# A change to a kernel

A Trainium2 kernel in raw Bass. Each change is traced through the code before it is run; then its result is given, and at the end why.

## The inputs

From the reference program:

~~~python
D_MODEL = 1024
BATCH = 1
SEQ = 512
DEPTH = 1
GRID_W = 64
CTX_LEN = 256
NA_HEADS = 8
NA_HEAD_DIM = 64
NA_WIDTH = NA_HEADS * NA_HEAD_DIM
NA_KH = 8
NA_KW = 16
NA_QB_W = 16
NA_KB_W = NA_QB_W + NA_KW
NA_NCB = GRID_W // NA_QB_W
HG_HEADS = 4
HG_DK = 128
HG_WIDTH = HG_HEADS * HG_DK
HG_CHUNK = 64
MIX_WIDTH = NA_WIDTH + HG_WIDTH
IN_COLS = 3 * NA_WIDTH + 5 * HG_WIDTH
PEER_HEADS = 8
PEER_NKEYS = 128
PEER_EXPERTS = PEER_NKEYS * PEER_NKEYS
PEER_TOPK = 16
PEER_DQ = 256
PEER_BLOCK = 128
N_MOD = 6
EPS = 1e-6
SB_HEADS = 8
SB_HEAD_DIM = 64
SB_WIDTH = SB_HEADS * SB_HEAD_DIM
MLA_HEADS = 8
MLA_NOPE_DIM = 64
MLA_ROPE_DIM = 32
MLA_V_DIM = 64
MLA_Q_RANK = 384
MLA_KV_RANK = 256
MLA_WIDTH = MLA_HEADS * MLA_V_DIM
MLA_QK_DIM = MLA_NOPE_DIM + MLA_ROPE_DIM
Q_BLOCK = 128
ROPE_BASE = 10000.0
SPLITS = (SB_WIDTH, SB_WIDTH, SB_WIDTH, SB_WIDTH,
          MLA_Q_RANK, MLA_KV_RANK, MLA_ROPE_DIM, MLA_WIDTH,
          D_MODEL, D_MODEL)
IN_WIDTH = int(sum(SPLITS))
def setup_inputs(seed=0):
    out = dict(first_inputs(seed))
    for name, value in second_inputs(seed + 1).items():
        if name != "x":
            out[name + "_2"] = value
    return out
def setup_inputs(seed=0):
    import zlib
    import numpy as np
    out = dict(_drawn_inputs(seed))
    spreads = {}
    factors = {'ctx': 2.833,
     'b_mod': 5.407,
     'norm1': 5.118,
     'norm2': 3.796,
     'na_rpb': 8.0,
     'hg_lb': 5.201,
     'hg_norm': 6.613,
     'b_ada_2': 8.0,
     'norm_gain_2': 8.0,
     'q_norm_gain_2': 8.0,
     'w_uq_2': 6.682,
     'kv_norm_gain_2': 8.0,
     'w_ukv_2': 3.224,
     'w_branch_b_2': 3.332,
     'final_norm_gain_2': 2.773}
    for name, (base, spread) in spreads.items():
        noise = np.random.default_rng([zlib.crc32(name.encode()), seed]).standard_normal(out[name].shape)
        drawn = base * np.exp(spread * noise) if base else spread * noise
        out[name] = jnp.asarray(drawn.astype(out[name].dtype))
    for name, factor in factors.items():
        out[name] = (out[name] * factor).astype(out[name].dtype)
    return out
~~~

## The kernel

This version passes the check below. Parts that the changes do not touch are left out, as marked.

~~~python
from contextlib import ExitStack
import numpy as np
import concourse.bass as bass
from concourse import mybir
F32 = mybir.dt.float32
F32R = mybir.dt.float32r
U32 = mybir.dt.uint32
BF16 = mybir.dt.bfloat16
I32 = mybir.dt.int32
ALU = mybir.AluOpType
ACT = mybir.ActivationFunctionType
AX = mybir.AxisListType
P = 128
D = 1024
T = 512
C = 256
# ... lines 17 to 20 left out
HG = 4
# ... lines 22 to 24 left out
NKEYS, TOPK, PH = 128, 16, 8
# ... lines 26 to 31 left out
_COLS = [("c", 8), ("c_ctx", 8), ("c_2", 8), ("b_mod", 48), ("norm1", 8), ("norm2", 8), ("norm_f", 8),
         ("b_ada_2", 24), ("norm_gain_2", 8), ("q_norm_gain_2", 3), ("kv_norm_gain_2", 2),
         ("final_norm_gain_2", 8), ("hg_norm", 4), ("hg_lb", 16)]
# ... lines 35 to 40 left out
def col(k, name, a=0, b=None):
    start, count = COL[name]
    return k.cols[:, start + a:start + (count if b is None else b)]
# ... lines 44 to 64 left out
    def link(ins):
        k.links += 1
        ins.then_inc(k.linked, 1)
        eng.wait_ge(k.linked, k.links)
    return link
def phase_project(k):
    nc, ps = k.nc, k.ps
    with ExitStack() as ctx:
# ... lines 73 to 87 left out
        ctxT = tiles(flat(k.mixT)[:, 0:2048], C)
        spare = tiles(flat(k.mixT)[:, 0:2048], PIECE1)
        c_row, sig = flat(k.mixT)[:, 2048:3072], tiles(flat(k.mixT)[:, 3072:4096], 512)
        row_gate = flat(k.mixT)[:, 3072:4096]
        c_row_2 = flat(k.hgate)[:, 0:1024]
        late_w, vnat = tiles(flat(k.xT)[:, 0:2048], D), tiles(flat(k.xT)[:, 2048:4096], 512)
        sufc = flat(k.xT)[:, 2048:4096].rearrange("p (d h t) -> p d h t", d=2, h=HG)
        pred_f = flat(k.xT)[:, 0:14 * P]
        rx, rc = k.ic[:, 0, :], k.ic[:, 1, 0:C]
        squares = [tiles(flat(k.kT)[:, 0:2048], T), tiles(flat(k.raws)[:, 0:2048], T), tiles(flat(k.kT)[:, 0:2048], C)]
        mod_rows = flat(k.hgate)
        mod_w = [[k.vw[:]], [tiles(k.u_first[:], CHUNK), k.hq[:]], [k.fx[0][:], k.fx[1][:]], [k.ix[:], k.qT[:]]]
# ... lines 100 to 117 left out
        dests = {"in0": lambda n: k.qT[:, n, :], "in1": lambda n: k.kT[:, n, 0:T], "in3": lambda n: k.hq[:, n, :],
                 "in4": lambda n: k.fx[0][:, n, :], "in5": lambda n: k.fx[1][:, n, :], "in7": lambda n: k.hgate[:, n, :]}
# ... lines 120 to 223 left out
        def _(dve):
            link = chain(dve, k)
            dve.wait_ge(load_cols, 16)
            lb0, lb1 = col(k, "hg_lb", 0, 8), col(k, "hg_lb", 8, 16)
# ... lines 228 to 231 left out
            dve.tensor_tensor(sc[:, :, 0], col(k, "c"), sgc[:, 0:8], ALU.mult).then_inc(silu_c, 1)
            dve.tensor_tensor(sc[:, :, 1], col(k, "c_ctx"), sgc[:, 8:16], ALU.mult).then_inc(silu_c, 1)
            dve.wait_ge(lb_exp, 1)
            link(dve.tensor_tensor(lbt[:, 2, :], lbt[:, 0, :], lbt[:, 1, :], ALU.add))
            link(dve.reciprocal(lbt[:, 3, :], lbt[:, 2, :]))
            link(dve.tensor_tensor(lbt[:, 0, :], lbt[:, 0, :], lbt[:, 3, :], ALU.mult))
            link(dve.tensor_scalar(lbt[:, 1, :], lbt[:, 0, :], -1.0, 1.0, ALU.mult, ALU.add))
            for h in range(2):
                dve.wait_ge(squared, h + 1)
                dve.tensor_reduce((rx, row_gate[:, 0:T])[h], squares[h].rearrange("p k t -> p t k"), AX.X, ALU.add).then_inc(gathered, 1)
            dve.wait_ge(squared, 3)
            dve.tensor_reduce(rc, squares[2].rearrange("p k t -> p t k"), AX.X, ALU.add).then_inc(gathered, 1)
# ... lines 244 to 246 left out
            link(dve.reciprocal(rx, rx))
# ... lines 248 to 252 left out
            link(dve.reciprocal(rc, rc))
# ... lines 254 to 256 left out
            b16 = col(k, "b_mod", 0, 16).unsqueeze(2).to_broadcast([P, 16, 2])
            link(dve.tensor_tensor(m1[:], ps[:, 7, 0:32].rearrange("p (j s) -> p j s", s=2), b16, ALU.add))
            g8 = col(k, "norm1").unsqueeze(2).to_broadcast([P, 8, 2])
# ... lines 260 to 285 left out
            def forget_gates(d):
                dve.wait_ge(evac, done_by[at[f"in{4 + d}"] + 3])
                for h in range(HG):
# ... lines 289 to 293 left out
            def context_scan(d):
# ... lines 295 to 299 left out
                for h in range(HG):
# ... lines 301 to 312 left out
            for p in range(NP):
# ... lines 314 to 320 left out
                if p == NP - 2:
# ... lines 322 to 324 left out
                    dve.tensor_tensor(k.mod[:, 16:48], late[:, 0:LATE_MODS], col(k, "b_mod", 16, 48), ALU.add)
                    dve.tensor_tensor(k.ada[:], late[:, LATE_MODS:LATE], col(k, "b_ada_2"), ALU.add)
# ... lines 327 to 336 left out
        def _(act):
# ... lines 338 to 344 left out
            for h in range(2):
                act.wait_ge(load_x[h], 16)
                act.activation(squares[h], k.xT[:, 4 * h:4 * h + 4, :], ACT.Square).then_inc(squared, 1)
            act.wait_ge(load_c, 16)
            act.wait_ge(gathered, 1)
            act.activation(squares[2], ctxT, ACT.Square).then_inc(squared, 1)
# ... lines 351 to 457 left out
def recurrent_steps():
    steps = [("ctx", d, 0) for d in range(2)]
    for unit in range(HG):
# ... lines 461 to 464 left out
def phase_mix(k):
    nc, ps = k.nc, k.ps
# ... lines 467 to 472 left out
    HP = 2
# ... lines 474 to 478 left out
    with ExitStack() as ctx:
# ... lines 480 to 485 left out
        state = sb("ctx_state", [P, 2, HG, P])
        suf = sb("suf", [P, HP, T])
        A = sb("A_diag", [P, HP * TILES, P])
        pred, toep, mask = k.pred, k.toep, k.mask
        first = k.raws[:].rearrange("p r c -> p (r c)")
        aoff = first[:, 0:12 * P].rearrange("p (h i t) -> p h i t", h=HP, i=6)
        pT = first[:, 12 * P:12 * P + 2 * T].rearrange("p (i t) -> p i t", i=2)
        kk, qd, kd = sb("kk", [P, HP, T]), sb("qd", [P, 2, HP, T]), sb("kd", [P, 2, HP, T])
# ... lines 494 to 496 left out
        exped, recip, normed = k.sem("na_exp"), k.sem("na_recip"), k.sem("na_normed")
# ... lines 498 to 503 left out
        av, squares, norm_mm = k.sem("av_done"), k.sem("hg_squares"), k.sem("hg_norm_mm")
        rooted, rin, hg_out = k.sem("hg_rooted"), k.sem("hg_root_in"), k.sem("hg_out")
# ... lines 506 to 515 left out
        def heads(unit):
            return slice(HP * (unit // 2), HP * (unit // 2) + HP)
# ... lines 518 to 520 left out
        def totals(pre, s, d):
# ... lines 522 to 524 left out
            return [x[:, :, at:at + 1].to_broadcast([P, HP * T // (2 * m), m]) for x in (a, b)]
# ... lines 526 to 534 left out
        def _(pool):
            for unit in range(HG):
# ... lines 537 to 565 left out
        def _(pe):
# ... lines 567 to 577 left out
            def turn(i):
                pe.wait_ge(normed, i + 1)
# ... lines 580 to 584 left out
            def values(i):
                h, c = items[i]
                pair = i // 2
                pe.wait_ge(turned_sb, i + 1)
                if i % 2 == 0 and pair:
                    pe.wait_ge(stored, pair)
# ... lines 591 to 596 left out
            def context(d):
                if d:
                    pe.wait_ge(turned_c_sb, 1)
                for i in range(2 * HG):
# ... lines 601 to 605 left out
                for h in range(HG):
# ... lines 607 to 610 left out
            def level(unit, s):
                d, H = unit % 2, HP * (unit // 2)
                if s == 0:
# ... lines 614 to 616 left out
                    elif unit % 2 == 0:
                        pe.wait_ge(rin, HP * (unit // 2))
                    q, key, x = k.hq, kk, H
# ... lines 620 to 623 left out
                if s <= LEV:
                    for h in range(HP):
# ... lines 626 to 633 left out
                elif s == 8:
                    pe.wait_ge(level_cp, n_cp(unit, LEV, 0))
                    for h in range(HP):
# ... lines 637 to 641 left out
                else:
                    pe.wait_ge(level_cp, n_cp(unit, LEV, 1))
                    pe.wait_ge(off_cp, 2 * unit + 1)
                    for h in range(HP):
# ... lines 646 to 650 left out
            def read_out(unit):
                d, H = unit % 2, HP * (unit // 2)
# ... lines 653 to 657 left out
                elif d == 0:
                    pe.wait_ge(hg_out, HP * (unit // 2))
                for h in range(HP):
# ... lines 661 to 673 left out
                    last.then_inc(av, 1)
            def norms(pair):
                for h in range(HP):
                    pe.wait_ge(squares, HP * pair + h + 1)
                    pe.matmul(ps[:, 4 + h, :], k.ones[:], k.mixT[:, 4 + HP * pair + h, :], start=True,
# ... lines 679 to 696 left out
        def _(act):
            def copies(unit, s):
# ... lines 699 to 701 left out
                if s == 8:
                    if unit:
                        act.wait_ge(av, HP * unit)
# ... lines 705 to 709 left out
            def squared(pair):
                for h in range(HP):
                    act.wait_ge(av, 2 * HP * pair + HP + h + 1)
                    act.activation(k.mixT[:, 4 + HP * pair + h, :], ps[:, 6 + h, :], ACT.Square).then_inc(squares, 1)
            def roots(pair):
                for h in range(HP):
                    act.wait_ge(rin, HP * pair + h + 1)
                    root = k.hq[:, HP * pair + h, :]
                    act.activation(root, root, ACT.Sqrt).then_inc(rooted, 1)
            for n in range(SLOTS_N):
# ... lines 720 to 723 left out
                if 0 <= n - 1 < N:
                    act.wait_ge(recip, n)
                    act.activation(s_sb[:, (n - 1) % 3, :], s_sb[:, (n - 1) % 3, :], ACT.Copy,
                                   scale=sums[:, n - 1, 1:2]).then_inc(normed, 1)
# ... lines 728 to 750 left out
                if 0 <= n - 3 < N and (n - 3) % 2:
                    pair = (n - 3) // 2
                    hp, c = divmod(pair, NCB)
                    act.wait_ge(summed, 2 * pair + 2)
                    act.activation(k.mixT[:, hp, :].rearrange("p (r c l) -> p c r l", r=ROWS, c=NCB)[:, c],
                                   ps[:, 3, 0:P].rearrange("p (r l) -> p r l", r=ROWS),
                                   ACT.Copy).then_inc(stored, 1)
        @block.vector
        def _(dve):
            link = chain(dve, k)
            def item(n):
                h, c = items[n]
                dve.wait_ge(table, variant[c] + 1)
                dve.wait_ge(scored, n + 1)
                if n >= 3:
                    dve.wait_ge(turned, n - 2)
                dve.tensor_tensor_reduce(
                    s_sb[:, n % 3, 0:WIN].rearrange("p (r x) -> p r x", r=ROWS),
                    ps[:, n % 2, 0:WIN].rearrange("p (r x) -> p r x", r=ROWS), bias[:, variant[c], :, h, :],
                    1.0, LOWEST, ALU.add, ALU.max, mx[:, n, 0:1]).then_inc(maxed, 1)
                dve.tensor_tensor_reduce(s_sb[:, n % 3, WIN:512], ps[:, n % 2, WIN:512], k.zeros[:, 0:C], 1.0, LOWEST,
                                         ALU.add, ALU.max, mx[:, n, 1:2]).then_inc(maxed, 1)
                dve.wait_ge(maxed, 2 * n + 2)
                dve.tensor_reduce(mx[:, n, 2:3], mx[:, n, 0:2], AX.X, ALU.max, negate=True).then_inc(nmax, 1)
            def inverse(i):
                dve.wait_ge(exped, i + 1)
                dve.reciprocal(sums[:, i, 1:2], sums[:, i, 0:1]).then_inc(recip, 1)
            def copied(unit, s):
                d = unit % 2
                for h in range(HP):
                    dve.wait_ge(level_mm, n_mm(unit, s, h))
                    src = ps[:, 4 + h, :].rearrange("p (i t) -> p i t", t=P)
                    dst = A[:, TILES * h:TILES * (h + 1), :]
                    if s == 0:
                        if unit and h == 0:
                            dve.wait_ge(av, HP * unit)
                        ins = dve.tensor_tensor(dst, src, k.ident[:].unsqueeze(1).to_broadcast([P, TILES, P]), ALU.mult)
                    else:
                        dve.wait_ge(level_cp, n_cp(unit, s - 1, h))
                        ins = dve.copy_predicated(
                            dst, pred[:, d, s - 1, :].unsqueeze(1).to_broadcast([P, TILES, P]), src)
                    ins.then_inc(level_cp, 1)
            def q_free(unit, s):
                m = 10 * unit + s - 1
                if m < 2:
                    return
                if s >= 3:
                    dve.wait_ge(level_mm, n_mm(unit, s - 2))
                elif s == 2:
                    dve.wait_ge(av, HP * unit)
                else:
                    dve.wait_ge(level_mm, n_mm(unit - 1, 9))
            def level(unit, s):
                d, H = unit % 2, heads(unit)
                pre = k.fx[d][:, H, :]
                if s == 0:
                    if unit:
                        dve.wait_ge(k_ready, n_k(unit - 1, 9))
                    dve.tensor_scalar(kk[:], pre, -1.0, 1.0, ALU.mult, ALU.add).then_inc(kk_ready, 1)
                    return
                q_free(unit, s)
                q = qd[:, (10 * unit + s - 1) % 2]
                if 10 * unit + s - 1 < 2:
                    if unit == 0 and s == 1:
                        dve.wait_ge(state_mm, 2)
                    dve.tensor_tensor(q, k.hq[:, H, :], pre, ALU.mult).then_inc(q_ready, 1)
                else:
                    dve.tensor_tensor(halves(q, s, d)[1], halves(k.hq[:, H, :], s, d)[1], halves(pre, s, d)[1],
                                      ALU.mult).then_inc(q_ready, 1)
                tot_s, tot_q = totals(pre, s, d)
                if s < 9:
                    dve.wait_ge(k_ready, n_k(unit, s))
                    side = halves(suf, s, d)[0]
                    dve.tensor_tensor(side, side, tot_q, ALU.mult).then_inc(suf_done, 1)
                    dve.wait_ge(suf_done, n_suf(unit, s))
                dve.wait_ge(q_ready, n_q(unit, s))
                side = halves(pre, s, d)[1]
                link(dve.tensor_tensor(side, side, tot_s, ALU.mult))
                if s - 1 <= LEV:
                    copied(unit, s - 1)
            def read_out(unit):
                q_free(unit, 10)
                dve.tensor_tensor(qd[:, (10 * unit + 9) % 2], k.hq[:, heads(unit), :], k.fx[unit % 2][:, heads(unit), :],
# ... lines 834 to 851 stand in the diff
                              toep[:, :, :, off:off + KB].rearrange("p a h m -> p (a h) m"),
                              mask[:, 0, :].unsqueeze(1).to_broadcast([P, ROWS * NH, KB]), ALU.add).then_inc(table, 1)
            for n in range(SLOTS_N):
# ... lines 855 to 860 stand in the diff
                    item(n)
                if 0 <= n - 1 < N:
                    inverse(n - 1)
# ... lines 864 to 869 stand in the diff
GW2 = EXPERT_TILES * P
UH = 4
UNITS = (T // P) * 2 * PH // UH
DENSE = T - P
SELF = T // P - 1
BATCH = 8
BATCHES = DENSE // BATCH
PER_BLOCK = TOKEN_BLOCK // BATCH
BLOCKS = DENSE // TOKEN_BLOCK
PICKS = PH * TOPK
RING = 5
PICK_AT = 16
TURN_AT = 43
SPREAD_AT = 44
def unit_step(u):
    return OUT_G + 2 + 2 * u if u < 4 else OUT_G + 10 + 9 * (u - 4) // 4
def pick_step(n):
    if n < 44:
        return PICK_AT + (SPREAD_AT - PICK_AT) * n // 44
    if n < 106:
        return SPREAD_AT + BATCHES // EXPERT_TILES * (n - 44) // 62
    return GROUPS - 8 + 8 * (n - 106) // 22
# ... lines 892 to 898 stand in the diff
    pe.matmul(out, wh, ml, start=False, stop=False)
    return pe.matmul(out, wl, mh, start=False, stop=stop)
def phase_peer(k):
    nc, ps = k.nc, k.ps
    TT = T // P
    HH = 2 * PH
    UP = UH // 2
    GE = EXPERT_TILES
    TB = TOKEN_BLOCK
    OUT_T, WQ_T = GE * OUT_G, GE * WQ_G
    with ExitStack() as ctx:
        def sb(name, shape, dt=F32, where=ctx):
            return where.enter_context(nc.sbuf_tensor(name, shape, dt))
        h_high, h_low = sb("h_high", [P, KT, T], F32R), sb("h_low", [P, KT, T], F32R)
        u_raw = [k.u_first, sb("u_second", [P, KT * GW2])]
        u_high, u_low = sb("u_high", [P, 2, KT * GW2], F32R), sb("u_low", [P, 2, KT * GW2], F32R)
        gel = sb("gelu", [P, 4, DENSE])
        h_tok, row_sum = sb("h_by_token", [P, D]), sb("row_sum", [P, D])
        row_no, row_gate, row_dot, row_w = (sb("row_index", [P, PICKS], U32), sb("row_gate", [P, PICKS]),
                                            sb("row_dot", [P, PICKS]), sb("row_weight", [P, PICKS]))
        a2, iota = sb("c_gain", [P, 8]), sb("iota", [P, P, 2], BF16)
        io_int = sb("io_int", [P, P], I32)
        rt = sb("c_root", [P, T])
        with ExitStack() as up:
            qp = sb("peer_q", [P, HH, T], where=up)
            sel = sb("peer_sel", [P, TT, 3, PH * TOPK], where=up)
            rest = up.enter_context(ExitStack())
            keys = sb("peer_keysT", [P, HH, NKEYS], where=rest)
            s_sb = sb("peer_s", [P, 3, UH, NKEYS], where=rest)
            s_cut = sb("peer_s_cut", [P, UH, NKEYS], where=rest)
            cand = sb("peer_cand", [P, UP, TOPK * TOPK], where=rest)
            pick = sb("peer_pick", [P, 2, UP * TOPK, TOPK], where=rest)
            top = sb("peer_top", [P, TT, PH, TOPK], where=rest)
            val = sb("peer_val", [P, UH, TOPK], where=rest)
            ind, indf = sb("peer_ind", [P, UH, TOPK], U32, where=rest), sb("peer_indf", [P, UH, TOPK], where=rest)
            pos, half = sb("peer_pos", [P, UP * TOPK], U32, where=rest), sb("peer_half", [P, 2, UP * TOPK], U32, where=rest)
            small, io16 = sb("peer_small", [P, 2, TT, PH], where=rest), sb("io16", [P, TOPK], I32, where=rest)
            rest.close()
            gs = sb("gates_sb", [P, 2, NKEYS, TB], where=up)
        with ExitStack() as spread:
            ones_of = sb("one_hots", [P, 2, 2, BATCH // 2, P, 2], BF16, where=spread)
            gated = sb("gated_one_hots", [P, 2, 3, BATCH // 2, P, 2], BF16, where=spread)
            gateT = sb("gateT", [P, 2, DENSE], where=spread)
            selT = sb("selT", [P, 5, DENSE], BF16, where=spread)
        v_raw = sb("v_raw", [P, 2, GE, D])
        v_high, v_low = sb("v_high", [P, 2, GE, D], F32R), sb("v_low", [P, 2, GE, D], F32R)
        w = sb("weighted", [P, 2, GE, DENSE])
        w_high, w_low = sb("w_high", [P, 2, GE, DENSE], F32R), sb("w_low", [P, 2, GE, DENSE], F32R)
        squares_1, squares_2 = k.mixT, v_raw[:].rearrange("p a j (h t) -> p (a j h) t", t=T)
        cand_cut = s_cut[:].rearrange("p (h two) n -> p h (two n)", two=2)
        squares, full = qp[:, 0:KT], qp[:, KT:2 * KT]
        quarters = k.mixT[:].rearrange("p (r two) t -> p r (two t)", two=2)
        gr = [x[:, 0:BLOCKS * 2 * GE * TB].rearrange("p (n j t) -> p n j t", n=BLOCKS, j=2 * GE) for x in u_raw]
        e_sq, e_sum, e_eps, e_root, e_y = k.squared, k.summed, k.root_in, k.root_out, k.scaled
        resid = k.sem("c_resid")
        u_in, u_hi, u_split, u_mm, u_ev = k.u_in, k.w_highs, k.w_split, k.sem("u_mm"), k.sem("u_evac")
        h_hi, h_split, keys_in = k.h_highs, k.h_lows, k.sem("peer_keys_loaded")
        s_mm, s_ready, s_used = k.sem("peer_s_mm"), k.sem("peer_s_ready"), k.sem("peer_s_used")
        io_ready, shifted, exped, selected = k.sem("io_ready"), k.sem("top_shifted"), k.sem("top_exp"), k.sem("selected")
        turned, turned_sb = k.sem("sel_turned"), k.sem("sel_turned_sb")
        spilled = k.in_slot
        built, mixed, evac, wrote = k.sem("onehots"), k.sem("gates_mm"), k.sem("gates_evac"), k.sem("gates_written", 2)
        v_in, v_hi, v_split, v_mm = k.sem("v_loaded", 2), k.sem("v_highs"), k.sem("v_split"), k.sem("v_mm")
        g_in, w_in = k.sem("g_loaded", 2), k.sem("w_loaded", 2)
        weighted, w_hi, w_split, d_mm = k.sem("weighted_ready"), k.sem("w_highs"), k.sem("w_split"), k.sem("d_mm")
        e_resid, f_squared, f_added = k.sem("e_resid"), k.sem("f_squared"), k.sem("f_squares_added")
        h_turned, h_tokens = k.sem("h_turned"), k.sem("h_by_token_ready")
        row_in, row_used, indexed = k.sem("row_loaded", RING), k.sem("row_used"), k.sem("row_indexed")
        row_gelu = k.sem("row_gelu")
        v = k.dram["peer_v"].rearrange("(g j p) d -> g p j d", p=P, j=GE)
        gates = k.gates.rearrange("p n (g j) t -> g p n (j t)", j=2 * GE)
        gelu = k.gelu
        order = [SELF] + [tt for tt in range(TT) if tt != SELF]
        per_tile = HH // UH
        units_at = {g: [u for u in range(UNITS) if unit_step(u) == g] for g in range(GROUPS)}
        picks_at = {g: [n for n in range(PICKS) if pick_step(n) == g] for g in range(GROUPS)}
        rows_at = {q: [n for n in range(PICKS) if row_step(n) == q] for q in range(U_G)}
        dots_at = {g: [n for n in range(PICKS) if dot_step(n) == g] for g in range(GROUPS + 1)}
        block = ctx.enter_context(nc.Block())
        def row_of(total):
            slot = total % RING
            return quarters[:, slot, :] if slot < 4 else row_sum[:] if total < PICKS else h_tok[:]
# ... lines 981 to 991 left out
        def _(sp):
# ... lines 993 to 1025 left out
            sp.wait_ge(u_split, OUT_PIECES + WQ_G + U_G - 1)
# ... lines 1027 to 1030 left out
            sp.wait_ge(u_split, OUT_PIECES + WQ_G + U_G)
            gate_pair(1)
            spill(GROUPS - 1)
            for r in range(4):
                sp.wait_ge(spilled[r], 16 * ((PIECES_BEFORE + GE * U_G) // 4))
            for g in range(2, U_G):
                load(g)
                if g % 2 and g // 2 + 1 < U_G // 2:
# ... lines 1039 to 1041 left out
        def _(pool):
# ... lines 1043 to 1046 left out
            def rows_by_index(n, table, total):
                if total >= PICKS and total % RING == 4 and total < PICKS + RING:
                    pool.wait_ge(row_used, PICKS)
# ... lines 1050 to 1054 left out
            for x in range(WQ_G + U_G):
# ... lines 1056 to 1065 left out
            for q in range(U_G):
                for n in rows_at[q]:
                    rows_by_index(n, k.dram["peer_v"], PICKS + n)
        @block.tensor
        def _(pe):
# ... lines 1071 to 1075 left out
            def square_sum(t):
                pe.wait_ge(e_sq, SQUARES_BEFORE + t + 1)
                return pe.matmul(ps[:, 7, :], k.ones[:], squares[:, t, :], start=t == 0, stop=t == KT - 1)
# ... lines 1079 to 1090 left out
            def spread(m):
                pe.wait_ge(built, m + 1)
                for x, bank in gate_banks(m):
                    if x >= 4:
                        pe.wait_ge(evac, x - 3)
                    for i in range(4):
                        pair, j = divmod(x % 2 * 4 + i, 2)
                        for part in range(3):
                            last = pe.matmul(ps[:, bank, i * P:(i + 1) * P], ones_of[:, m % 2, 1, pair, :, j],
                                             gated[:, m % 2, part, pair, :, j], start=part == 0, stop=part == 2)
# ... lines 1101 to 1149 left out
            def down(g):
                pe.wait_ge(v_split, g + 1)
                pe.wait_ge(w_split, g + 1)
                b, final = g % 2, g == U_G - 1
                for n in range(KT):
                    if g == 0 and n < 4:
                        pe.wait_ge(u_ev, WQ_T + GE * U_G - 3 + n)
# ... lines 1157 to 1166 left out
            for g in range(U_G):
                if g == U_G - 1:
                    pe.wait_ge(row_used, 2 * PICKS)
# ... lines 1170 to 1176 left out
        def _(act):
# ... lines 1178 to 1192 left out
            for t in range(KT):
                act.activation(h_high[:, t, :], k.mixT[:, t, :], ACT.Copy).then_inc(h_hi, 1)
            high(1 - OUT_G)
            for t in range(KT):
                act.wait_ge(resid, t + 1)
                act.activation(squares[:, t, :], k.xT[:, t, :], ACT.Square).then_inc(e_sq, 1)
# ... lines 1199 to 1254 left out
            act.wait_ge(row_used, PICKS)
            act.activation(row_dot[:], row_dot[:], ACT.Gelu).then_inc(row_gelu, 1)
            for g in range(1, U_G):
                high_v(g)
                high_w(g)
            for t in range(KT):
                act.wait_ge(e_resid, t + 1)
                act.activation(squares_1[:, t, :], k.xT[:, t, :], ACT.Square).then_inc(f_squared, 1)
                if t == 0:
                    act.wait_ge(v_split, U_G)
                act.activation(squares_2[:, t, :], k.xT[:, t, :], ACT.Square,
                               scale=col(k, "norm_f", t, t + 1)).then_inc(f_squared, 1)
        @block.vector
        def _(dve):
            link = chain(dve, k)
            link(dve.scalar_tensor_tensor(a2[:], k.mod[:, 32:40], 1.0, col(k, "norm2"), ALU.add, ALU.mult))
# ... lines 1271 to 1275 left out
            for t in range(KT):
                dve.wait_ge(h_hi, TILES_BEFORE + t + 1)
                dve.tensor_tensor(h_low[:, t, :], k.mixT[:, t, :], h_high[:, t, :].bitcast(F32), ALU.subtract).then_inc(h_split, 1)
# ... lines 1279 to 1290 left out
            link(dve.reciprocal(rt[:], rt[:]))
# ... lines 1292 to 1356 left out
            def softmax(tts, n):
# ... lines 1358 to 1361 left out
                link(dve.reciprocal(small[:, 1, tts], small[:, 0, tts]))
# ... lines 1363 to 1436 left out
            def row(n):
                total = PICKS + n
# ... lines 1439 to 1447 left out
            for g in range(U_G):
# ... lines 1449 to 1551 left out
def second_block(k):
    nc, ps = k.nc, k.ps
    R, S = slice(NOPE, QKD), slice(QKD, QKD + ROPE)
# ... lines 1555 to 1558 left out
    with ExitStack() as ctx:
# ... lines 1560 to 1565 left out
        M = sb("mqkv", [P, 20, T])
# ... lines 1567 to 1580 left out
        full, squares, rt = M[:, 0:8], M[:, 8:16], M[:, 16]
# ... lines 1582 to 1591 left out
        n_sq, n_sum, n_eps, n_root, n_y, t_high, t_low = (k.sem(f"n2_{x}") for x in (
            "squared", "summed", "mean", "rooted", "scaled", "highs", "lows"))
# ... lines 1594 to 1637 left out
        def _(pe):
# ... lines 1639 to 1715 left out
            def values(n):
                kind, h, i = items[n]
                v, pair = (sv if kind == "stick" else mv), n // 8
                pe.wait_ge(turned_sb, n + 1)
                if n % 8 == 0 and pair >= 2:
                    pe.wait_ge(stored, pair - 1)
                a = DH * (h % 2)
                for j in range(i + 1):
                    last = pe.matmul(ps[a:a + DH, 4 + pair % 2, i * P:(i + 1) * P], v[:, j, h * DH:(h + 1) * DH],
# ... lines 1725 to 1742 left out
            for j in range(ATTENDED, len(TILES2)):
                tile(j)
                kind, n, _ = TILES2[j]
                if kind == "wo" and n >= 2:
                    pe.wait_ge(n_sq, 5 + n - 1)
                    pe.matmul(ps[:, 5, :], k.ones[:], squares[:, n - 2, :], start=n == 2, stop=False)
            for t in (6, 7):
                pe.wait_ge(n_sq, 5 + t + 1)
                last = pe.matmul(ps[:, 5, :], k.ones[:], squares[:, t, :], start=False, stop=t == 7)
            last.then_inc(n_sum, 1)
        @block.scalar
        def _(act):
# ... lines 1755 to 1823 left out
            for j in range(PROJECTED):
# ... lines 1825 to 1836 left out
                if (kind, n) == ("sq", 2):
                    for x, root in enumerate((rtq, rtkv)):
                        act.wait_ge(n_eps, x + 3)
                        act.activation(root, root, ACT.Sqrt).then_inc(n_root, 1)
# ... lines 1841 to 1856 left out
            for j in range(ATTENDED, len(TILES2)):
# ... lines 1858 to 1864 left out
                if kind == "wo":
                    act.wait_ge(dve_read, read_by(BY_DVE, j + 1))
                    act.activation(squares[:, n, :], k.xT[:, n, :], ACT.Square).then_inc(n_sq, 1)
            act.wait_ge(n_eps, 5)
            act.activation(rt, rt, ACT.Sqrt).then_inc(n_root, 1)
            for t in range(KT):
                act.wait_ge(n_y, O0 + t + 1)
                act.activation(full[:, t, :], full[:, t, :], ACT.Copy,
                               scale=col(k, "final_norm_gain_2", t, t + 1)).then_inc(o_done, 1)
        @block.vector
        def _(dve):
# ... lines 1876 to 1947 left out
            def finish(n):
# ... lines 1949 to 1958 left out
                else:
                    link(dve.reciprocal(sums[:, n, 1:2], sums[:, n, 0:1]))
                    dve.tensor_scalar(w[:, n % 3, 0:W], w[:, n % 3, 0:W], sums[:, n, 1:2], None, ALU.mult).then_inc(ready, 1)
            def store(pair):
                dve.wait_ge(summed, 8 * pair + 8)
                if pair == 0:
                    dve.wait_ge(mk_rot, 1)
                o = (so if pair < 4 else mo)[:, pair % 4, :]
                dve.tensor_copy(o, ps[:, 4 + pair % 2, :]).then_inc(stored, 1)
            link(dve.scalar_tensor_tensor(a3[:], k.ada[:, 8:16], 1.0, col(k, "norm_gain_2"), ALU.add, ALU.mult))
            link(dve.tensor_tensor(a3[:], a3[:], col(k, "norm_f"), ALU.mult))
# ... lines 1970 to 1973 left out
            link(dve.reciprocal(rt, rt))
# ... lines 1975 to 1985 left out
            for j in range(PROJECTED):
# ... lines 1987 to 1994 left out
                if (kind, n) == ("sq", 0):
                    dve.wait_ge(n_root, 2)
                    link(dve.reciprocal(rt1, rt1))
                if kind in ("sk", "sv"):
                    t = n + 4 * (kind == "sv")
                    dve.scalar_tensor_tensor(k.xT[:, t, :], k.xT[:, t, :], col(k, "norm_f", t, t + 1), rt1, ALU.mult, ALU.mult)
                if (kind, n) == ("sq", 1):
                    dve.wait_ge(n_sum, 1)
                    for x, (root, bank, size) in enumerate(((rtq, 4, 3 * P), (rtkv, 5, 2 * P))):
                        dve.tensor_scalar(root, ps[:, bank, :], 1.0 / size, EPS, ALU.mult, ALU.add).then_inc(n_eps, 1)
                if (kind, n) == ("sq", 3):
                    dve.wait_ge(n_root, 4)
                    link(dve.reciprocal(rtq, rtq))
                    link(dve.reciprocal(rtkv, rtkv))
                if kind == "sk":
                    for t in ((0, 1), (2,), (3,), (4,))[n]:
                        gain = col(k, "q_norm_gain_2", t, t + 1) if t < 3 else col(k, "kv_norm_gain_2", t - 3, t - 2)
# ... lines 2012 to 2040 left out
            link(dve.reciprocal(rt, rt))
            for t in range(KT):
                dve.tensor_tensor(full[:, t, :], k.xT[:, t, :], rt, ALU.mult).then_inc(n_y, 1)
def build(nc, dram, out):
    with ExitStack() as ctx:
# ... lines 2046 to 2054 left out
        k.ps = ctx.enter_context(nc.psum_tensor("ps", [P, 8, 512], F32))
# ... lines 2056 to 2068 left out
        k.mixT = sb("mixT", [P, KT, T], where=first)
        k.u_first = sb("u_first", [P, KT * EXPERT_TILES * P], where=first)
        k.u_in, k.preds, k.table_in = sem("u_loaded", 2), sem("pred_loaded"), sem("rpb_loaded")
        with ExitStack() as hg:
            k.hq = sb("hq", [P, HG, T], where=hg)
            k.fx = [sb(f"fx{d}", [P, HG, T], where=hg) for d in range(2)]
            k.fc = [k.u_first[:, d * HG * C:(d + 1) * HG * C].rearrange("p (h t) -> p h t", h=HG) for d in range(2)]
            k.hgate = sb("hgate", [P, HG, T], where=hg)
# ... lines 2077 to 2090 left out
        k.gelu = nc.dram_tensor("gelu_up", [U_G, P, EXPERT_TILES, DENSE], F32, kind="Internal").ap()
# ... lines 2092 to 2137 left out
~~~

## The check

Each version is built for the chip and then run in the instruction-level simulator with its race detector on. The run must end, and the outputs must be finite and agree with the reference within bounds. A version can fail by a data race, a semaphore race, a deadlock, NaN or inf, wrong values, a read of memory that it has not written, or a refusal by the build. The simulator fills memory that was never written with NaN and refuses most reads of bytes that still belong to an earlier tile.

## Change 1, to the kernel above

~~~diff
--- before.py
+++ after.py
@@ -834,18 +834,20 @@
                                   ALU.mult).then_inc(q_ready, 1)
             def norms(pair):
                 for h in range(HP):
+                    x = HP * pair + h
+                    dve.wait_ge(av, 2 * HP * pair + HP + h + 1)
+                    dve.scalar_tensor_tensor(k.hgate[:, x, :], ps[:, 6 + h, :], col(k, "hg_norm", x, x + 1), k.hgate[:, x, :],
+                                             ALU.mult, ALU.mult).then_inc(hg_out, 1)
+                for h in range(HP):
                     root = k.hq[:, HP * pair + h, :]
                     dve.wait_ge(norm_mm, HP * pair + h + 1)
                     dve.tensor_scalar(root, ps[:, 4 + h, :], 1.0 / P, EPS, ALU.mult, ALU.add).then_inc(rin, 1)
-                for h in range(HP):
-                    x = HP * pair + h
-                    root = k.hq[:, x, :]
-                    dve.wait_ge(rooted, x + 1)
-                    link(dve.reciprocal(root, root))
-                    dve.scalar_tensor_tensor(root, ps[:, 6 + h, :], col(k, "hg_norm", x, x + 1), root, ALU.mult,
-                                             ALU.mult).then_inc(hg_out, 1)
-                    dve.wait_ge(hg_out, x + 1)
-                    dve.tensor_tensor(k.mixT[:, 4 + x, :], root, k.hgate[:, x, :], ALU.mult)
+            def normed(x):
+                root = k.hq[:, x, :]
+                dve.wait_ge(rooted, x + 1)
+                link(dve.reciprocal(root, root))
+                dve.wait_ge(hg_out, x + 1)
+                dve.tensor_tensor(k.mixT[:, 4 + x, :], root, k.hgate[:, x, :], ALU.mult)
             dve.wait_ge(k.table_in, 32)
             off = TABLE_AT[0]
             dve.tensor_tensor(bias[:, 0].rearrange("p a h m -> p (a h) m"),
@@ -855,6 +857,8 @@
                 for kind, x, s in fill[n]:
                     if kind == "level":
                         level(x, s)
+                        if x == 2 and s in (1, 2):
+                            normed(s - 1)
                     elif kind == "out":
                         read_out(x)
                 if n < N:
@@ -864,6 +868,9 @@
                 for kind, x, s in fill[n]:
                     if kind == "norm":
                         norms(x)
+                        if x == HG // HP - 1:
+                            for h in range(HP):
+                                normed(HP * x + h)
 OUT_G, WQ_G = 4, 8
 U_G = NKEYS // EXPERT_TILES
 GROUPS = OUT_G + WQ_G + U_G
@@ -892,7 +899,7 @@
 def dot_step(n):
     return pick_step(n) + 1
 def row_step(n):
-    return n * (U_G - 3) // PICKS
+    return 1 + n * (U_G - 3) // PICKS
 def split3(pe, out, weights, moving, start, stop):
     (wh, wl), (mh, ml) = weights, moving
     pe.matmul(out, wh, mh, start=start, stop=False)
~~~

### Trace

1. The diff, in order.
 - Hunk 1, `norms(pair)` on Vector: the product from `ps[:, 6 + h, :]` now goes in place into `k.hgate[:, x, :]`, gated by `av`, and increments `hg_out`. It precedes the `rin` writes of `k.hq` from banks 4 and 5.
 - Hunk 1, new `normed(x)`: it waits on `rooted`, takes the reciprocal of `k.hq[:, x, :]`, waits on `hg_out`, then writes `k.mixT[:, 4 + x, :]`.
 - Hunk 2: `normed(0)` follows `level(2, 1)`, and `normed(1)` follows `level(2, 2)`.
 - Hunk 3: pair 1 calls `normed(2)` and `normed(3)` straight after `norms(1)`.
 - Hunk 4: `row_step` is one group later.

2. Arithmetic of the new product. Before: root = (ps·gain)·(1/r), then times hgate. After: hgate = (ps·gain)·hgate, then times 1/r. The product is the same in another fp32 order. Each x in 0..3 gets one `norms` write and one `normed` call. Operands of the new `scalar_tensor_tensor`: one PSUM tensor, one SBUF tensor, a [P, 1] SBUF column, SBUF output. The Trainium skill's limit of one PSUM tensor input per Vector instruction is kept. In and out have the same pattern, and all start at partition 0.

3. Is `ps[:, 6 + h, :]` complete when read? Pair 0, h=0 waits `av` ≥ 3 and h=1 waits ≥ 4; pair 1 waits ≥ 7 and ≥ 8. Scalar's `squared` uses the identical expression, `2 * HP * pair + HP + h + 1`, for the same bank. The `q_free` wait `av >= HP * unit` fits two increments per unit. Unit 1's head 0 therefore gives 3, and the second direction has been accumulated.

4. Can Tensor overwrite bank 6 or 7 too early? `hg_out` used to come after `rooted`, hence after the Scalar square. It now shows only that Vector's read is done. `read_out(2)` waits `hg_out >= 2`, which leaves the Scalar read to be covered. Tensor's own `norms(0)` has `pe.wait_ge(squares, HP * pair + h + 1)`, and the `squares` increment sits on the Square activation that reads the bank. Does Tensor reach `norms(0)` before `read_out(2)`? `level(2, 0)` waits `rin >= 2`; Vector raises `rin` only after `norm_mm`, which Tensor's `norms(0)` must produce. So it has passed the `squares` waits first.

5. Vector and Scalar now both read bank 6+h, released by the same `av` value and with nothing ordering them. Is that a fault under the check? The Trainium skill states that on hardware two engines reading one bank and quadrant at once raise a collision, reads included. Formerly the Vector read followed `rooted`, so the two could not overlap. The new pair really is unordered. Both are reads, though: no byte depends on their order, and a detector of conflicting accesses needs a write. Whether the simulator's detector counts read against read as a bank conflict is not settled by any printed line. This stays open as the main risk.

6. `k.hgate` is now written in the mix phase. The other printed uses are in `phase_project`: `c_row_2`, `mod_rows` and the `in7` destination. In the mix phase, printed lines touch it only in `norms` and `normed`. Its read moved ahead of the `norm_mm` and `rooted` waits; the passing version had no wait specific to hgate there. The projection phase fills it, though its completion lines and the start of this block are left out. The write is in place by one instruction, and `dve.wait_ge(hg_out, x + 1)` covers the later read by the same engine.
 Counts: the increments run x = 0, 1, 2, 3, all from Vector, so x + 1 is met only when write x is done.

7. Waits on the roots. `norms` writes `k.hq[:, x]`, `rin` = x+1; Scalar takes the root, `rooted` = x+1; `normed(x)` waits for that, `link` completes the reciprocal, then the multiply reads it. Between `norms(0)` and `normed(1)`, unit 2 touches `k.hq[:, heads(2)]` = 2:4, and pair 0's roots are in 0:2. Unit 2's Tensor level takes `H` = 2. No overlap.

8. Could `normed(0)` be issued before `norms(0)`, since a slot runs levels first and norms last? `level(2, 1)` ends with `copied(2, 0)`, which waits `level_mm` for unit 2, s=0. Tensor issues that after `pe.wait_ge(rin, HP * (unit // 2))`, that is `rin >= 2`, and only Vector's `norms(0)` gives it. The base runs to the end, so `norms(0)` is issued before `level(2, 1)`. The preceding branch of the `elif` is left out, but the bank reuse needs this wait for unit 2.
 Scalar's `roots(0)` formerly completed while Vector was stalled inside `norms(0)`, so it needs nothing Vector issues later. The deferred wait cannot make a cycle.

9. `mixT[:, 4 + x]` is written later. The square's readers are Tensor's `norms` matmuls; `norm_mm` → `rin` → `rooted` orders the write after them. Scalar's `stored` copies write `k.mixT[:, hp]` with hp 0..3, disjoint from 4..7. Consumers come in the next phase. Pair 1 writes immediately after `norms(1)`, before the block ends. Inside that call `norms(1)` raises `rin` to 3 and 4 with no wait on `rooted` in between, so Scalar can proceed.

10. `hg_out` is earlier for pair 0, so `read_out(2)`'s wait on it no longer covers `rooted`. Its output banks 6 and 7 were settled in step 4. Roots read `k.hq`, and Sqrt writes `k.hq` 0:2; neither involves those banks.

11. `row_step`. `BATCHES` = 48, and the pick schedule (`SPREAD_AT` 44 plus `BATCHES // EXPERT_TILES`, meeting `GROUPS - 8`) fits `EXPERT_TILES` = 2: 44+24 = 68 and `GROUPS` = 76, so `U_G` = 64. Old steps: n=0 → 0, n=64 → 30, n=127 → 60. New: 1, 31, 61. All lie under 64, so `rows_at` still holds all 128 rows in order.
 Tensor waits `row_used >= 2 * PICKS` at g = 63, after step 61. Pool's `rows_by_index` sequence is the same. At total 129 it waits `row_used` 128, from the dots, unaffected.
 Scalar's gelu comes before `high_v(1)`; the first row now comes a group later. Vector's row body and loop are left out, so a special case at g = 0 cannot be checked.

12. Weighing. No write was found unordered, no wait lost its producer, and the counts agree. Riskiest is the Vector read of `ps[:, 6 + h, :]` beside Scalar's Square: against Tensor it is closed by `pe.wait_ge(hg_out, ...)` and `pe.wait_ge(squares, ...)`, and against Scalar it is read against read only. The forecast is a pass, with a bank-conflict report as the chief alternative.

Verdict before the run: it passes the check (chance of passing: 77 in 100).

### Result

The version failed with a data race.

~~~text
PsumBankConflict: PSUM bank conflict (core 0): Activation READ(ps) and the earlier DVE READ(ps) both use PSUM bank 6, partitions 0-31, and nothing orders them: the earlier instruction is DVE instruction #448 and engine Activation is only synchronized with DVE instructions through #447.
Prior Instruction I-4096 : DVE TensorScalarPtr wait:S[av_done]>=3 out=[dt.float32@hgate_set:[[2048, 128], [1, 512]]] in=[dt.float32@ps_set+3072:[[4096, 128], [1, 512]], dt.float32@cols_set+141:[[161, 128], [1, 1]], dt.float32@hgate_set:[[2048, 128], [1, 512]]] op0=AluOpType.mult reverse0=False op1=AluOpType.mult reverse1=False apply_transpose=False is_tensor_scalar_addr=False is_scalar_tensor_tensor=True is_tensor_tensor_scan=False negate_second_output=False  update:S[hg_out]++1
Current Instruction I-3545 : ACT Activation wait:S[av_done]>=3 out=[dt.float32@mixT_set+2048:[[4096, 128], [1, 512]]] in=[dt.float32@ps_set+3072:[[4096, 128], [1, 512]], 0, 1, 0] func=ActivationFunctionType.Square  update:S[hg_squares]++1
~~~

## Trying a fix

Step 5 named this hazard. DVE #448, I-4096, and Activation I-3545 both wait `av_done` >= 3 and read bank 6, partitions 0-31; Activation knows DVE only through #447. Vector must instead wait for `squares`, raised by that Square, which itself waits for `av`, for every head and pair.

~~~diff
--- before.py
+++ after.py
@@ -836,5 +836,5 @@
                 for h in range(HP):
                     x = HP * pair + h
-                    dve.wait_ge(av, 2 * HP * pair + HP + h + 1)
+                    dve.wait_ge(squares, HP * pair + h + 1)
                     dve.scalar_tensor_tensor(k.hgate[:, x, :], ps[:, 6 + h, :], col(k, "hg_norm", x, x + 1), k.hgate[:, x, :],
                                              ALU.mult, ALU.mult).then_inc(hg_out, 1)
~~~

Each Vector read of bank 6 or 7 now follows the Square on it, and `hg_out` keeps Tensor off until both reads are done. The counts run 1 to 4 from Scalar alone. No new cycle arises: the `norm_mm` wait in the same call already needed both `squares` increments. What remains is a hidden fault, chiefly `row_step` now leaving group 0 empty beside left-out Vector and Pool lines. That risk looks modest. Chance of passing: 88 in 100.

The patched version passed the check.

The run confirms that the `squares` wait closes the bank conflict for both heads and both pairs, with no second fault behind it; it was not made on a chip. The patch cures the fault. It gives up only the overlap of Vector's product with Scalar's Square. The product still comes ahead of the root, and the deferred `normed` calls stay. The `row_step` hunk passed with the rest, and no run tested it alone.

## Why change 1 failed

The deciding rule comes from the message, which rejects two unordered READs of one bank, and from the Trainium skill's page on PSUM: two engines on one bank and 32-partition quadrant at once collide, reads included. Before the change, the chain from Scalar's Square through Tensor's norm matmul and `rin` to `rooted` held Vector's read back. On a chip, that page records the collision error, completion with status 1004 and mostly wrong data for colliding readers whenever the two reads overlap. This kernel on a chip: not run.

The trace in hindsight. The forecast of the trace was wrong. Step 5 found the exact pair and the skill's rule that reads against reads collide, and kept it open as the main risk, but it leaned toward a pass on "a detector of conflicting accesses needs a write". That was assumed without support. Its "no byte depends on their order" is also false for a chip, where reads that collide mostly return wrong data. The check lists a data race as a failure, and the result files a conflict between two READs under it. The skill page defines such a conflict by bank and quadrant, not by bytes changed.

Step 12 repeated the error with "against Scalar it is read against read only", and it forecast a pass on "No write was found unordered".

Step 4 holds: Tensor's overwrite is covered by `squares` and `hg_out`. Step 3's counts, 3, 4, 7 and 8, are right. Step 11's values 68 and 76 agree with `U_G` = 64, and the run of the patched version reported no fault there.

To carry over. When a change moves a PSUM access or changes its wait, list every other engine's access to that bank and quadrant, reads included, and require a semaphore chain or a draining barrier between each pair. Waiting for the same semaphore value does not by itself order two engines against each other.
